# A change to a kernel

A Trainium2 kernel in raw Bass. Each change is traced through the code before it is run; then its result is given, and at the end why.

## The inputs

From the reference program:

~~~python
D_MODEL = 1024
BATCH = 1
SEQ = 256
DEPTH = 2
CHUNK = 64
BLOCK = 128
N_META = 16
PAD_FRONT = BLOCK - N_META
HEAD_DIM = 64
SB_WIDTH = D_MODEL // 2
SB_HEADS = SB_WIDTH // HEAD_DIM
RWKV_WIDTH = D_MODEL // 2
RWKV_HEADS = RWKV_WIDTH // HEAD_DIM
DECAY_RANK = max(32, round(1.8 * D_MODEL ** 0.5 / 32) * 32)
AAA_RANK = max(32, round(1.8 * D_MODEL ** 0.5 / 32) * 32)
MV_RANK = max(32, round(1.3 * D_MODEL ** 0.5 / 32) * 32)
GATE_RANK = max(32, round(0.6 * D_MODEL ** 0.8 / 32) * 32)
RWKV_COLS = 3 * RWKV_WIDTH + DECAY_RANK + AAA_RANK + GATE_RANK
RWKV_SPLITS = (RWKV_WIDTH, RWKV_WIDTH + DECAY_RANK, 2 * RWKV_WIDTH + DECAY_RANK,
               3 * RWKV_WIDTH + DECAY_RANK, 3 * RWKV_WIDTH + DECAY_RANK + AAA_RANK)
RWKV_GN_EPS = 64e-5
SWA_Q_HEADS = 8
SWA_KV_HEADS = 2
SWA_GROUPS = SWA_Q_HEADS // SWA_KV_HEADS
SWA_WIDTH = SWA_Q_HEADS * HEAD_DIM
SWA_KV_WIDTH = SWA_KV_HEADS * HEAD_DIM
WINDOW = 128
WINDOW_CHUNKS = WINDOW // CHUNK
N_BRANCH = 3
~~~

The reference program's inputs, by name, type and shape:

~~~text
x: float32 [1, 256, 1024]
meta_tokens: float32 [16, 1024]
rel_bias: float32 [32, 8]
norm_mix: float32 [2, 1024]
w_in: float32 [2, 1024, 7200]
tshift_mu: float32 [2, 1824]
rwkv_w0: float32 [2, 512]
rwkv_w2: float32 [2, 64, 512]
rwkv_a0: float32 [2, 512]
rwkv_a2: float32 [2, 64, 512]
rwkv_g2: float32 [2, 160, 512]
rwkv_k_k: float32 [2, 512]
rwkv_k_a: float32 [2, 512]
rwkv_r_k: float32 [2, 8, 64]
rwkv_ln_g: float32 [2, 512]
rwkv_ln_b: float32 [2, 512]
vres_mu: float32 [1, 1024]
vres_w1: float32 [1, 1024, 32]
vres_w2: float32 [1, 32, 512]
vres_b: float32 [1, 512]
sinks: float32 [2, 8]
w_proj_a: float32 [2, 512, 1024]
w_proj_b: float32 [2, 512, 1024]
w_proj_c: float32 [2, 512, 1024]
w_out: float32 [2, 1024, 1024]
norm_ffn: float32 [2, 1024]
dense_w_gate: float32 [1, 1024, 3584]
dense_w_up: float32 [1, 1024, 3584]
dense_w_down: float32 [1, 3584, 1024]
moe_router: float32 [1, 1024, 8]
moe_w_gate: float32 [1, 8, 1024, 3584]
moe_w_up: float32 [1, 8, 1024, 3584]
moe_w_down: float32 [1, 8, 3584, 1024]
norm_final: float32 [1024]
~~~

## The kernel

This version passes the check below. Parts that the changes do not touch are left out, as marked.

~~~python
from contextlib import ExitStack
import numpy as np
import concourse.bass as bass
from concourse import mybir
F32 = mybir.dt.float32
F32R = mybir.dt.float32r
I32 = mybir.dt.int32
U32 = mybir.dt.uint32
ALU = mybir.AluOpType
ACT = mybir.ActivationFunctionType
AX = mybir.AxisListType
P = 128
D = 1024
KT = D // P
SEQ, META = 256, 16
T = SEQ + META
DEPTH = 2
HD = 64
HALF = D // 2
NP_ = HALF // P
CH = 64
PADC = 48
TP = T + PADC
NCH = TP // CH
NXC = SEQ // CH
FF = 3584
FG = FF // 512
# ... lines 28 to 32 left out
COL_CQ, COL_CK, COL_GATE = 3360, 3872, 4128
NBUCKET = 32
# ... lines 35 to 40 stand in the diff
QS = HD ** -0.5
# ... lines 42 to 49 left out
PARAM_COLS = {}
# ... lines 51 to 58 left out
PER_LAYER = dict(
# ... lines 60 to 63 left out
    w_mm=3, w_ev=3, w_in=1, v_mm=2, v_ev=2, k_sq=1, k_sum=1, k_rt=1, k_mul=1, b_pr=1, b_sum=1, b_bn=1,
# ... lines 65 to 71 stand in the diff
    rows = lambda w: w.rearrange("(k p) n -> p k n", p=P)
    for l in range(DEPTH):
        wl = rows(w_in[l])
        def cols(name, c0, n):
            out.append((l, name, "k", [(slice(0, 4), 0, n, wl[:, 0:4, c0:c0 + n]),
                                       (slice(4, 8), 0, n, wl[:, 4:8, c0:c0 + n])]))
# ... lines 78 to 84 left out
        cols("Bk", COL_K, 512)
        cols("Bv", COL_V, 512)
# ... lines 87 to 120 stand in the diff
            return ctx.enter_context(nc.sbuf_tensor(name, shape, dt))
        sems = {}
        def S(name):
            if name not in sems:
                sems[name] = ctx.enter_context(nc.semaphore(name))
            return sems[name]
        def at(name, l, i):
            assert 0 <= i < PER_LAYER[name], name
# ... lines 129 to 134 stand in the diff
        wwa = sb("wwa", [P, HALF])
# ... lines 136 to 142 left out
        bias0 = sb("bias0", [P, 4, 80])
# ... lines 144 to 150 stand in the diff
        egc = sb("egc", [P, NP_, NCH])
        state = sb("state", [P, NP_, CH])
        small = sb("small", [P, 64])
        def pinned(name, shape, offset):
            return nc.alloc_sbuf_tensor_at(name, shape, F32R, offset=offset)
        at1 = -(-nc.sbuf_base // 32) * 32
        area1 = sb("area1", [P, 2 * 3 * 2048])
        at2 = -(-nc.sbuf_base // 32) * 32
        area2 = sb("area2", [P, 12544])
        WH = [pinned(f"WH{i}", [P, 2048], at1 + 4 * 2048 * 2 * i) for i in range(3)]
# ... lines 161 to 166 stand in the diff
            return cst[:, o + lo:o + (w if n is None else lo + n)]
# ... lines 168 to 170 left out
        def carve(area, specs):
            got, o = [], 0
            for shape in specs:
                n = int(np.prod(shape))
                v = area[:, o:o + n]
                if len(shape) == 2:
                    v = v.rearrange("p (a b) -> p a b", b=shape[1])
                if len(shape) == 3:
                    v = v.rearrange("p (a b c) -> p a b c", b=shape[1], c=shape[2])
                got.append(v)
                o += n
            assert o <= area.shape[1], (o, area.shape)
            return got
# ... lines 184 to 187 left out
        (Bbd, Kbd, Hbd, VTbd, Vbd, Ubd, Sbd, BT, HT, TT, TI, PW, NTb, M2bd) = carve(area1, [(4, P)] * 14)[:14]
        AA, Vst, Xst, Ust, KR = carve(area1[:, 14 * 512:], [(8, CH), (4, CH), (4, CH), (4, CH), (8, CH)])
# ... lines 190 to 197 stand in the diff
        (_, hnT, MS, MH, SEL, SELT, YE, MR) = carve(
            area2, [(KT, T), (2, D), (512,), (512,), (4, SLOTS), (SEQ,), (D,), (192,)])
# ... lines 200 to 202 left out
        def W(name, s_, l, c, i=0):
# ... lines 204 to 220 left out
        block = ctx.enter_context(nc.Block())
        landed_at = []
        total = [0] * RING
        for i, (_, _, kind, _) in enumerate(chunks):
# ... lines 225 to 228 left out
        for f in range(FG):
# ... lines 230 to 232 left out
            MOE_ORDER.append(("u", f))
        MOE_ORDER.append(("d", FG - 1))
# ... lines 235 to 246 stand in the diff
        def expert_loads(sp, e, n, run):
            for i, (kind, f) in enumerate(MOE_ORDER):
                b = (MOE0 + i) % RING
                w = {"g": mg, "u": mu_, "d": md}[kind]
                if kind == "d":
                    src = w[0, e, 512 * f:512 * f + 512, :].rearrange("(k p) n -> p k n", p=P)
                    dst = ring[b][:, :].rearrange("p (k n) -> p k n", k=4)
                    halves = [(dst[:, 0:2], src[:, 0:2]), (dst[:, 2:4], src[:, 2:4])]
                else:
                    src = w[0, e, :, 512 * f:512 * f + 512].rearrange("(k p) n -> p k n", p=P)
# ... lines 257 to 263 stand in the diff
            if before:
# ... lines 265 to 278 left out
        def _(sp):
# ... lines 280 to 286 stand in the diff
                    elif kind == "w":
                        dst = buf[:, :].rearrange("p (k n) -> p k n", k=4)[:, a, :]
                    elif kind == "c":
                        dst = buf[64 * a:64 * a + 64, :].rearrange("p (k n) -> p k n", k=4)
                    else:
                        dst = buf[:, :].rearrange("p (k j g d) -> p k j g d", k=8, j=4, g=2)[:, :, :, a, :]
                    if kind == "q":
                        for k in range(KT):
                            sp.dma_start(dst[:, k], src[:, k]).then_inc(S(f"landed{i % RING}"), 16)
                    else:
                        sp.dma_start(dst, src).then_inc(S(f"landed{i % RING}"), 16)
            for_all_experts(sp, expert_loads)
            for h in range(2):
                sp.wait_ge(S("out_copied"), 2 * h + 2)
                sp.dma_start(out[0, h * P:(h + 1) * P, :], ostage[:, h, :]).then_inc(S("out_stored"), 16)
# ... lines 302 to 320 stand in the diff
                pe.wait_ge(S("sq_done"), at("sq_done", l, which) if l < DEPTH else 2 * DEPTH + 1)
# ... lines 322 to 324 left out
            def project(l, tiles, n0):
                for i, (w, lo) in enumerate(tiles):
# ... lines 327 to 329 left out
                    bank = i % 8
# ... lines 331 to 334 left out
            def column_tiles(l, name, widths, n0, first):
                buf = k8(chunk(l, name))
                c = 0
                for i, m in enumerate(widths):
# ... lines 339 to 341 left out
                    bank = (first + i) % 8
# ... lines 343 to 357 left out
            for l in range(DEPTH):
# ... lines 359 to 362 left out
                buf = k8(chunk(l, "Av"))
# ... lines 364 to 590 left out
                for p in range(4):
# ... lines 592 to 655 stand in the diff
                    ins = pe.matmul(PS[:, 0, 8 * t:8 * t + 8], xn[:, k, 1 + META + t * P:1 + META + (t + 1) * P],
# ... lines 657 to 668 left out
            pe.matmul(PS[:, 5, 8:16], C("before"), sel(1), start=False, stop=True, skip_group_check=True)
# ... lines 670 to 676 stand in the diff
                    for t in range(2):
# ... lines 678 to 687 stand in the diff
                    ins = pe.transpose(PS[:, 6, q * P:(q + 1) * P], MH[:, q * P:(q + 1) * P], C("ident"))
                ins.then_inc(S("e_ht"), 1)
            def expert_products(pe, e, n, run):
# ... lines 691 to 701 stand in the diff
                            k = 4 * half + i
                            x_, w_ = slice(k * SLOTS, (k + 1) * SLOTS), slice(i * 512, (i + 1) * 512)
                            ins = three_products(o, XGH[:, x_], XGL[:, x_], WH[s_][:, w_], WL[s_][:, w_], k == 0, k == KT - 1)
                    else:
                        if half == 0:
                            pe.wait_ge(S("e_htl"), n * FG + (f + 1))
# ... lines 708 to 727 left out
                for k in range(KT):
                    bank = (2, 3, 6, 7)[k // 2]
# ... lines 730 to 745 left out
        def _(act):
# ... lines 747 to 778 left out
            def toeplitz(dst, head0, r0, rows, unit_step, units, n):
                src = bass.AP(tensor=line.tensor, offset=head0 * CH * LINE + r0,
                              ap=[[LINE - 1, rows], [unit_step * CH * LINE, units], [1, n]])
                act.dma_start(dst, src).then_inc(S("bias_ready"), 16)
            for j2 in range(2):
                rows = slice(64 * j2, 64 * j2 + 64)
                toeplitz(bias0[rows, :, :], j2, LINE_TOP - META, 64, 2, 4, 80)
                toeplitz(biasb[rows, :, :], j2, LINE_TOP - 64, 64, 2, 4, P)
                for c in range(1, NXC):
                    toeplitz(biasm[rows, c - 1, :, :], j2, LINE_TOP - META - 64 * c, 64, 2, 4, META)
# ... lines 789 to 794 stand in the diff
                act.activation(rstd[:, :], rstd[:, :], ACT.Sqrt).then_inc(S("rt_done"), 1)
# ... lines 796 to 806 left out
            for l in range(DEPTH):
# ... lines 808 to 900 left out
                for c in range(NCH):
# ... lines 902 to 933 left out
                    act.activation(kr[:, :, 1, :], R[:, :, cc], ACT.Copy).then_inc(S("r_kr"), 1)
# ... lines 935 to 940 left out
                act.activation(K[:, :, PADC:TP], Y[:, :, PADC:TP], ACT.Square).then_inc(S("n_sq"), 1)
# ... lines 942 to 952 stand in the diff
                end_stage(act, "act")
# ... lines 954 to 965 stand in the diff
                ins = act.activation(hnT[:, t, :].rearrange("p (a b) -> p a b", a=2), PS[:, 1 + 2 * t:3 + 2 * t, :], ACT.Copy)
# ... lines 967 to 970 left out
            def gathered_high(act, wait_for):
                act.wait_ge(S("e_xg"), wait_for)
                act.activation(XGH[:, :].rearrange("p (a b) -> p a b", a=2), PS[:, 2:4, :], ACT.Copy).then_inc(S("e_xgh"), 1)
            def expert_highs(act, e, n, run):
# ... lines 975 to 977 left out
                def hidden_high(f):
                    act.wait_ge(S("e_ht"), n * FG + (f + 1))
                    act.activation(HTH[:, :], PS[:, 6, :], ACT.Copy).then_inc(S("e_hth"), 1)
                def scatter_rows(f):
                    act.wait_ge(S("e_st"), n + 1)
                    act.activation(SELT[:, :], PS[:, 7, 0:SEQ], ACT.Copy).then_inc(S("e_stc"), 1)
                events = {}
# ... lines 985 to 988 left out
                for j in range(HALVES):
                    i, half = j // 2, j % 2
# ... lines 991 to 998 stand in the diff
                act.wait_ge(S("w_used"), used(n, "d", FG - 1))
                act.activation(YE[:, :].rearrange("p (a b) -> p a b", a=2), PS[:, 4:6, :], ACT.Copy).then_inc(S("e_y"), 1)
# ... lines 1001 to 1003 left out
            for t in range(4):
                act.wait_ge(S("out_turned"), t + 1)
                act.activation(ostage[:, t // 2, 512 * (t % 2):512 * (t % 2) + 512], PS[:, 1 + t, :], ACT.Copy).then_inc(S("out_copied"), 1)
        @block.gpsimd
        def _(pool):
# ... lines 1009 to 1014 stand in the diff
                    cc = slice(c * CH, (c + 1) * CH)
# ... lines 1016 to 1021 left out
                    if c:
# ... lines 1023 to 1037 stand in the diff
            def v(ins):
                link(dve, ins, "dve_chain")
            tt = lambda o, a_, b_, op: dve.tensor_tensor(o, a_, b_, op)
# ... lines 1041 to 1046 stand in the diff
                dve.wait_ge(S("rt_done"), 2 * l + which + 1)
                v(dve.reciprocal(rstd[:, :], rstd[:, :]))
# ... lines 1049 to 1052 left out
            for l in range(DEPTH):
# ... lines 1054 to 1058 left out
                for h in range(8):
# ... lines 1060 to 1066 left out
                    if h % 2 == 1:
                        p = h // 2
                        dve.wait_ge(S("ya_done"), at("ya_done", l, p))
                        dve.tensor_copy(yA[:, p, :], PS[:, 4 + p % 2, 0:T]).then_inc(S("ya_copied"), 1)
                end_stage(dve, "dve")
                if l == 0:
                    dve.wait_ge(S("bias_ready"), 16 * 14)
# ... lines 1074 to 1079 stand in the diff
                    for g in range(2):
# ... lines 1081 to 1090 left out
                    o, _ = PARAM_COLS["sink_meta" if meta_q else "sink"]
# ... lines 1092 to 1107 left out
                def mix(X_, rows, mus, sem=None):
                    w = X_.shape[1]
                    d_ = DD[0:rows, 0:w, PADC:TP]
# ... lines 1111 to 1219 left out
                dve.scalar_tensor_tensor(Y[:, :, TR], PS[:, 0:4, 0:T], -1.0 / HD, Y[:, :, TR], ALU.mult, ALU.add).then_inc(S("n_d"), 1)
                dve.wait_ge(S("n_v"), at("n_v", l, 0))
                dve.tensor_scalar(K[:, :, TR], PS[:, 4:8, 0:T], 1.0 / HD, GN_EPS, ALU.mult, ALU.add).then_inc(S("n_e"), 1)
# ... lines 1223 to 1227 left out
                v(ins)
# ... lines 1229 to 1260 stand in the diff
            v(dve.tensor_copy(MR[:, 0:16], PS[:, 0, 0:16]))
# ... lines 1262 to 1267 left out
            dve.memset(small[:, 63:64], 0.0).then_inc(S("q_gap"), 1)
# ... lines 1269 to 1292 left out
            gates = MR[:, 32:48].rearrange("p (t e) -> p t e", t=2)
# ... lines 1294 to 1296 left out
            def expert_hidden(dve, e, n, run):
# ... lines 1298 to 1310 left out
                def hidden(f):
                    dve.wait_ge(S("w_used"), used(n, "u", f))
                    dve.wait_ge(S("e_s"), n * FG + (f + 1))
                    tt(MH[:, :], MS[:, :], PS[:, 2 * (f % 2) + 1, :], ALU.mult).then_inc(S("e_h"), 1)
                def hidden_low(f):
                    dve.wait_ge(S("e_hth"), n * FG + (f + 1))
                    tt(HTL[:, :], PS[:, 6, :], HTH[:, :].bitcast(F32), ALU.subtract).then_inc(S("e_htl"), 1)
                events = {}
                for f in range(FG):
                    at_half(events, "u", f, 1, 2).append((hidden, f))
                    at_half(events, "u", f, 1, 3).append((hidden_low, f))
# ... lines 1322 to 1330 stand in the diff
                dve.wait_ge(S("e_sc"), n + 1)
                halves = lambda x_: x_.rearrange("p (a b) n -> p a b n", b=2)
# ... lines 1333 to 1336 left out
            def gathered_low(wait_for):
                dve.wait_ge(S("e_xgh"), wait_for)
                tt(XGL[:, :].rearrange("p (a b) -> p a b", a=2), PS[:, 2:4, :], XGH[:, :].bitcast(F32).rearrange("p (a b) -> p a b", a=2),
                   ALU.subtract).then_inc(S("e_xgl"), 1)
# ... lines 1341 to 1430 left out
    arrays, args = {}, []
# ... lines 1432 to 1440 left out
~~~

## The check

Each version is built for the chip and then run in the instruction-level simulator with its race detector on. The run must end, and the outputs must be finite and agree with the reference within bounds. A version can fail by a data race, a semaphore race, a deadlock, NaN or inf, wrong values, a read of memory that it has not written, or a refusal by the build. The simulator fills memory that was never written with NaN and refuses most reads of bytes that still belong to an earlier tile.

## Change 1, to the kernel above

~~~diff
--- before.py
+++ after.py
@@ -35,6 +35,7 @@
 LINE = 336
 LINE_TOP = T - 1
 RING = 3
+DENSE_BLOCKS = (range(0, 4), range(4, FG))
 EPS = 1e-6
 GN_EPS = 64e-5
 DECAY_SCALE = -float(np.exp(-0.5))
@@ -65,7 +66,7 @@
     g_done=1, e_done=3, e_used=3,
     r_bd=5, r_kbd=5, r_kr=5, r_open=1,
     n_m=1, n_d=1, n_sq=1, n_v=1, n_e=1, n_s=1,
-    m_g=24, m_p=24, m_s=24, m_acc=24, o_mm=8, o_add=8,
+    m_s=6, m_read=6,
 )
 def weight_chunks(w_in, w_a, w_b, w_c, w_out, dg, du, dd):
     out = []
@@ -87,34 +88,45 @@
         out.append((l, "Bx", "k", [(slice(0, 8), 0, 64, wl[:, :, COL_W:COL_W + 64]),
                                    (slice(0, 8), 64, 224, wl[:, :, COL_A:COL_A + 224])]))
         for b, wp in enumerate((w_a, w_b, w_c)):
+            for h in range(2):
+                cols(f"G{b}{h}", COL_GATE + D * b + 512 * h, 512)
             if b < 2:
                 wr = rows(wp[l])
                 out.append((l, f"P{b}", "w", [(slice(0, 2), 0, 0, wr[:, 0:2, :]), (slice(2, 4), 0, 0, wr[:, 2:4, :])]))
             else:
                 wc = wp[l].rearrange("(g j d) n -> g d j n", g=2, j=4)
                 out.append((l, "P2", "c", [(g, 0, 0, wc[g]) for g in range(2)]))
-            for h in range(2):
-                cols(f"G{b}{h}", COL_GATE + D * b + 512 * h, 512)
         wo = rows(w_out[l])
         for h in range(2):
             out.append((l, f"O{h}", "k", [(slice(0, 4), 0, 512, wo[:, 0:4, 512 * h:512 * h + 512]),
                                           (slice(4, 8), 0, 512, wo[:, 4:8, 512 * h:512 * h + 512])]))
         if l == 0:
-            for f in range(FG):
-                for nm, w in (("DG", dg), ("DU", du)):
-                    wr = rows(w[0])
-                    out.append((l, f"{nm}{f}", "k",
-                                [(slice(0, 4), 0, 512, wr[:, 0:4, 512 * f:512 * f + 512]),
-                                 (slice(4, 8), 0, 512, wr[:, 4:8, 512 * f:512 * f + 512])]))
-            for f in range(FG):
-                wr = rows(dd[0, 512 * f:512 * f + 512, :])
-                out.append((l, f"DD{f}", "w", [(slice(0, 2), 0, 0, wr[:, 0:2, :]), (slice(2, 4), 0, 0, wr[:, 2:4, :])]))
+            for block in DENSE_BLOCKS:
+                for f in block:
+                    for nm, w in (("DG", dg), ("DU", du)):
+                        wr = rows(w[0])
+                        out.append((l, f"{nm}{f}", "k",
+                                    [(slice(0, 4), 0, 512, wr[:, 0:4, 512 * f:512 * f + 512]),
+                                     (slice(4, 8), 0, 512, wr[:, 4:8, 512 * f:512 * f + 512])]))
+                for f in block:
+                    wr = rows(dd[0, 512 * f:512 * f + 512, :])
+                    out.append((l, f"DD{f}", "w", [(slice(0, 2), 0, 0, wr[:, 0:2, :]), (slice(2, 4), 0, 0, wr[:, 2:4, :])]))
     return out
 def build_trunk(nc, x, meta, w_in, w_a, w_b, w_c, w_out, dg, du, dd, router, mg, mu_, md, w2, a2, g2, vw1, vw2,
                 rel_bias, consts, params, out):
     chunks = weight_chunks(w_in, w_a, w_b, w_c, w_out, dg, du, dd)
     position = {(l, n): i for i, (l, n, _, _) in enumerate(chunks)}
     MOE0 = len(chunks)
+    split_half, first_split = {}, {0: None, 1: None, "dense": None}
+    halves = 0
+    for l_, name, _, _ in chunks:
+        if name[0] in "GPOD":
+            stage = "dense" if name[0] == "D" else l_
+            if first_split[stage] is None:
+                first_split[stage] = halves
+            split_half[(l_, name)] = halves
+            halves += 2
+    BASE = halves
     line = nc.dram_tensor("bias_line", (NE, CH, LINE), F32, kind="Internal").ap()
     with ExitStack() as ctx:
         def sb(name, shape, dt=F32):
@@ -129,6 +141,7 @@
             return l * PER_LAYER[name] + i + 1
         ring = [sb(f"ring{i}", [P, 4096]) for i in range(RING)]
         hT = sb("hT", [P, KT, T])
+        at_xn = -(-nc.sbuf_base // 32) * 32
         xn = sb("xn", [P, KT, T + 1])
         cst = sb("cst", [P, NCONST])
         prm = sb("prm", [P, DEPTH, NPARAM])
@@ -144,7 +157,9 @@
         biasb = sb("biasb", [P, 4, P])
         biasm = sb("biasm", [P, 3, 4, META])
         biasq = sb("biasq", [64, 2, META])
+        at_ya = -(-nc.sbuf_base // 32) * 32
         yA = sb("yA", [P, NP_, T])
+        at_yc = -(-nc.sbuf_base // 32) * 32
         yC = sb("yC", [P, NP_, T])
         VF = sb("VF", [P, NP_, TP])
         rstd = sb("rstd", [P, T])
@@ -161,6 +176,13 @@
         WL = [pinned(f"WL{i}", [P, 2048], at1 + 4 * 2048 * (2 * i + 1)) for i in range(3)]
         XGH, XGL, HTH, HTL = [pinned(nm, [P, 1024 if i < 2 else 512], at2 + 4 * o)
                               for i, (nm, o) in enumerate((("XGH", 8448), ("XGL", 9472), ("HTH", 10496), ("HTL", 11008)))]
+        XL = pinned("XL", [P, KT, T + 1], at_xn)
+        YL = [pinned("YL0", [P, NP_, T], at_ya), pinned("YL1", [P, NP_, TP], at2), pinned("YL2", [P, NP_, T], at_yc)]
+        ML, XH = pinned("ML", [P, KT, T], at2 + 4 * 4 * TP), pinned("XH", [P, KT, T], at2 + 4 * (4 * TP + 2 * KT * T + 4 * T))
+        MH_ = XH
+        YH = [pinned(f"YH{b}", [P, NP_, T], at2 + 4 * (4 * TP + 3 * KT * T + 4 * T + b * NP_ * T)) for b in range(3)]
+        FXH = pinned("FXH", [P, KT, T], at2)
+        FHH, FHL = [pinned(nm, [P, 16, T], at2 + 4 * (KT * T + i * 16 * T)) for i, nm in enumerate(("FHH", "FHL"))]
         PS = ctx.enter_context(nc.psum_tensor("PS", [P, 8, 512], F32))
         def C(name, lo=0, n=None):
             o, w = CONST_COLS[name]
@@ -190,8 +212,8 @@
         R, K, V, LW, G, AI, KK, DD, GT = carve(area2, [(4, TP)] * 9)
         (PX,) = carve(area2[:, 9 * 4 * TP:], [(3, TP)])
         Y, BN = LW, G
-        (_, MG, SG, TMP) = carve(area2, [(4, TP), (KT, T), (2, T), (2, T)])
-        (_, HF, SF) = carve(area2, [(KT, T), (28, T), (4, T)])
+        (_, MG, SG, TMP) = carve(area2, [(4, TP), (KT, T), (KT, T), (4, T)])
+        (_, _, HF, SF) = carve(area2, [(KT, T), (16, T), (16, T), (4, T)])
         (SQ,) = carve(area2, [(KT, T)])
         LWG, SV = G, KK
         SQ_v = area2[:, 6 * 4 * TP:6 * 4 * TP + KT * T].rearrange("p (a b) -> p a b", b=T)
@@ -235,12 +257,20 @@
         assert len(MOE_ORDER) % RING == 0
         PER_BUF = len(MOE_ORDER) // RING
         HALVES = 2 * len(MOE_ORDER)
-        AHEAD = 6
         POOL_COLS = 768
         assert HALVES % 3 == 0
         first_half = {key: 2 * i for i, key in enumerate(MOE_ORDER)}
         def used(n, kind, f, half=1):
-            return n * HALVES + (first_half[(kind, f)] + half + 1 + 3)
+            return n * HALVES + (first_half[(kind, f)] + half + 1 + BASE)
+        half_chunk = [name for name in split_half for _ in range(2)]
+        def after_half(events, l, name, half):
+            return events.setdefault(split_half[(l, name)] + half + 2, [])
+        def split_stage(work, first, count, events):
+            for g in range(first, first + count + 2):
+                if g < first + count:
+                    work(g)
+                for do, *args in events.get(g, []):
+                    do(*args)
         def at_half(events, kind, f, half, later):
             events.setdefault(min(first_half[(kind, f)] + half + later, HALVES - 1), [])
             return events[min(first_half[(kind, f)] + half + later, HALVES - 1)]
@@ -257,7 +287,7 @@
                     dst = ring[b][:, :].rearrange("p (k n) -> p k n", k=8)
                     halves = [(dst[:, 0:4], src[:, 0:4]), (dst[:, 4:8], src[:, 4:8])]
                 for lo in ("w_lo_dve", "w_lo_pool"):
-                    sp.wait_ge(S(lo), n * HALVES + (2 * i - 2 * RING + 2 + AHEAD))
+                    sp.wait_ge(S(lo), n * HALVES + (2 * i - 2 * RING + 2 + BASE))
                 for d_, s_ in halves:
                     sp.dma_start(d_, s_).then_inc(S(f"landed{b}"), 16)
         def for_all_experts(eng, body, before=None):
@@ -280,7 +310,12 @@
             for i, (l, name, kind, parts) in enumerate(chunks):
                 buf = ring[i % RING]
                 if i >= RING:
-                    sp.wait_ge(S("chunk_used"), i - RING + 1)
+                    last = chunks[i - RING][:2]
+                    if last in split_half:
+                        for lo in ("w_lo_dve", "w_lo_pool"):
+                            sp.wait_ge(S(lo), split_half[last] + 2)
+                    else:
+                        sp.wait_ge(S("chunk_used"), sum(c[:2] not in split_half for c in chunks[:i - RING + 1]))
                 for a, c0, n, src in parts:
                     if kind == "k":
                         dst = buf[:, :].rearrange("p (k n) -> p k n", k=8)[:, a, c0:c0 + n]
@@ -302,19 +337,46 @@
             sp.wait_ge(S("out_stored"), 32)
         @block.tensor
         def _(pe):
-            used = [0]
             def chunk(l, name):
                 i = position[(l, name)]
-                assert i == used[0], (l, name, i, used[0])
                 pe.wait_ge(S(f"landed{i % RING}"), landed_at[i])
                 return ring[i % RING]
             def release(ins):
                 ins.then_inc(S("chunk_used"), 1)
-                used[0] += 1
             def k8(buf, n=512):
                 return buf[:, :].rearrange("p (k n) -> p k n", k=8)[:, :, 0:n]
             def k4(buf):
                 return buf[:, :].rearrange("p (k n) -> p k n", k=4)
+            def three_products(o, lh, ll, rh, rl, first, last):
+                pe.matmul(o, lh, rh, start=first, stop=False, skip_group_check=True)
+                pe.matmul(o, ll, rh, start=False, stop=False, skip_group_check=True)
+                return pe.matmul(o, lh, rl, start=False, stop=last, skip_group_check=True)
+            def half_ready(g):
+                pe.wait_ge(S("w_lo_dve"), g + 1)
+                pe.wait_ge(S("w_lo_pool"), g + 1)
+                return WH[g % 3], WL[g % 3]
+            def columns_half(l, name, half, bank0, xh, xl, before=None):
+                g = split_half[(l, name)] + half
+                wh, wl = half_ready(g)
+                if before:
+                    before()
+                for dt in range(4):
+                    for i in range(4):
+                        k, c = 4 * half + i, slice(i * 512 + dt * P, i * 512 + dt * P + P)
+                        ins = three_products(PS[:, bank0 + dt, 0:T], wh[:, c], wl[:, c], xh(k), xl(k), k == 0, k == KT - 1)
+                ins.then_inc(S("w_used"), 1)
+            def rows_half(l, name, half, xh, xl, first, last, before=None, mid=None):
+                g = split_half[(l, name)] + half
+                wh, wl = half_ready(g)
+                for d_ in range(KT):
+                    if before:
+                        before(d_)
+                    for i in range(2):
+                        k, c = 2 * half + i, slice(i * D + d_ * P, i * D + d_ * P + P)
+                        ins = three_products(PS[:, d_, 0:T], wh[:, c], wl[:, c], xh(k), xl(k), first and i == 0, last and i == 1)
+                    if mid and d_ == 3:
+                        ins.then_inc(S(mid), 1)
+                ins.then_inc(S("w_used"), 1)
             def spare():
                 return pe.drain()
             def norm(l, which):
@@ -592,64 +654,54 @@
                     ins = pe.matmul(PS[:, 4 + p, 0:T], C("headones"), K[:, p, PADC:TP], start=True, stop=True)
                 ins.then_inc(S("n_v"), 1)
                 end_stage(pe, "pe")
-                ycur = [yA[:, :, :], R[:, :, PADC:TP], yC[:, :, :]]
                 for b in range(3):
-                    wp = k4(chunk(l, f"P{b}"))
-                    i_p = used[0]
-                    used[0] += 1
                     for h in range(2):
-                        i_g = position[(l, f"G{b}{h}")]
-                        pe.wait_ge(S(f"landed{i_g % RING}"), landed_at[i_g])
-                        gb = k8(ring[i_g % RING])
-                        for dt in range(4):
-                            n = b * 8 + h * 4 + dt
-                            if n >= 4:
-                                pe.wait_ge(S("m_acc"), at("m_acc", l, n - 4))
-                            bank = n % 4
-                            for k in range(KT):
-                                ins = pe.matmul(PS[:, bank, 0:T], gb[:, k, dt * P:(dt + 1) * P], xn[:, k, 1:T + 1],
-                                                start=(k == 0), stop=(k == KT - 1))
-                            ins.then_inc(S("m_g"), 1)
-                            for k in range(4):
-                                ins = pe.matmul(PS[:, 4 + bank, 0:T], wp[:, k, (4 * h + dt) * P:(4 * h + dt + 1) * P],
-                                                ycur[b][:, k, :], start=(k == 0), stop=(k == 3))
-                            ins.then_inc(S("m_p"), 1)
-                        if h == 1:
-                            pe.drain().then_inc(S("chunk_used"), 3)
-                            used[0] += 2
-                pe.wait_ge(S("m_acc"), at("m_acc", l, 23))
+                        for half in range(2):
+                            def before():
+                                if b == 0 and h == 0:
+                                    pe.wait_ge(S("x_lo"), 7 * l + half + 1)
+                                elif b and half == 0:
+                                    pe.wait_ge(S("m_read"), at("m_read", l, 2 * (b - 1) + h))
+                            columns_half(l, f"G{b}{h}", half, 4 * h, lambda k: XH[:, k, :], lambda k: XL[:, k, 1:T + 1], before)
+                    pe.wait_ge(S("x_lo"), 7 * l + 3 + b)
+                    y_lo = [YL[0], YL[1][:, :, PADC:TP], YL[2]][b]
+                    for half in range(2):
+                        def before(d_):
+                            if half == 0 and d_ % 4 == 0:
+                                pe.wait_ge(S("m_s"), at("m_s", l, 2 * b + d_ // 4))
+                        rows_half(l, f"P{b}", half, lambda k: YH[b][:, k, :], lambda k: y_lo[:, k, :], half == 0, half == 1, before,
+                                  "m_p" if half else None)
                 for h in range(2):
-                    ob = k8(chunk(l, f"O{h}"))
-                    for dt in range(4):
-                        n = 4 * h + dt
-                        for k in range(KT):
-                            ins = pe.matmul(PS[:, n, 0:T], ob[:, k, dt * P:(dt + 1) * P], MG[:, k, :], start=(k == 0), stop=(k == KT - 1))
-                        ins.then_inc(S("o_mm"), 1)
-                    release(spare())
+                    for half in range(2):
+                        def before():
+                            if h == 0:
+                                pe.wait_ge(S("x_lo"), 7 * l + 6 + half)
+                        columns_half(l, f"O{h}", half, 4 * h, lambda k: MH_[:, k, :], lambda k: ML[:, k, :], before)
                 end_stage(pe, "pe")
                 norm(l, 1)
                 end_stage(pe, "pe")
                 if l == 0:
-                    for f in range(FG):
-                        for j, nm in enumerate(("DG", "DU")):
-                            buf = k8(chunk(l, f"{nm}{f}"))
-                            for i in range(4):
-                                if f:
-                                    pe.wait_ge(S("f_h"), 4 * (f - 1) + i + 1)
-                                for k in range(KT):
-                                    ins = pe.matmul(PS[:, 4 * j + i, 0:T], buf[:, k, i * P:(i + 1) * P], xn[:, k, 1:T + 1],
-                                                    start=(k == 0), stop=(k == KT - 1))
-                                ins.then_inc(S("f_mm"), 1)
-                            release(spare())
-                    pe.wait_ge(S("f_h"), 4 * FG)
-                    for f in range(FG):
-                        buf = k4(chunk(l, f"DD{f}"))
-                        for i in range(4):
-                            for d in range(KT):
-                                ins = pe.matmul(PS[:, d, 0:T], buf[:, i, d * P:(d + 1) * P], HF[:, 4 * f + i, :],
-                                                start=(f == 0 and i == 0), stop=(f == FG - 1 and i == 3))
-                        release(ins if f < FG - 1 else spare())
-                    pe.drain().then_inc(S("f_down"), 1)
+                    for n, block in enumerate(DENSE_BLOCKS):
+                        for f in block:
+                            for j, nm in enumerate(("DG", "DU")):
+                                for half in range(2):
+                                    def before():
+                                        if f == 0 and j == 0:
+                                            pe.wait_ge(S("fx_lo"), half + 1)
+                                        elif half == 0:
+                                            if f:
+                                                pe.wait_ge(S("f_h" if j else "f_s"), f)
+                                            if n and f == block[0]:
+                                                pe.wait_ge(S("f_acc"), 2 * n - 1 + j)
+                                    columns_half(l, f"{nm}{f}", half, 4 * j, lambda k: FXH[:, k, :], lambda k: XL[:, k, 1:T + 1], before)
+                        for f in block:
+                            pe.wait_ge(S("f_lo"), f + 1)
+                            if f == block[0]:
+                                pe.wait_ge(S("f_h"), block[-1] + 1)
+                            for half in range(2):
+                                q0 = 4 * (f - block[0])
+                                rows_half(l, f"DD{f}", half, lambda k: FHH[:, q0 + k, :], lambda k: FHL[:, q0 + k, :],
+                                          f == block[0] and half == 0, f == block[-1] and half == 1)
                     end_stage(pe, "pe")
             for t in range(2):
                 for k in range(KT):
@@ -670,7 +722,6 @@
             pe.matmul(PS[:, 5, 16:24], C("ones"), sel(0), start=True, stop=False, skip_group_check=True)
             pe.matmul(PS[:, 5, 16:24], C("ones"), sel(1), start=False, stop=True, skip_group_check=True).then_inc(S("q_rank"), 1)
             end_stage(pe, "pe")
-            pe.drain().then_inc(S("w_used"), 3)
             def gather(wait_for):
                 pe.wait_ge(S("e_sel"), wait_for)
                 for k in range(KT):
@@ -678,10 +729,6 @@
                         ins = pe.matmul(PS[:, 2 + k // 4, (k % 4) * SLOTS:(k % 4 + 1) * SLOTS], hnT[:, t, k * P:(k + 1) * P],
                                         SEL[:, t, :], start=(t == 0), stop=(t == 1))
                 ins.then_inc(S("e_xg"), 1)
-            def three_products(o, lh, ll, rh, rl, first, last):
-                pe.matmul(o, lh, rh, start=first, stop=False, skip_group_check=True)
-                pe.matmul(o, ll, rh, start=False, stop=False, skip_group_check=True)
-                return pe.matmul(o, lh, rl, start=False, stop=last, skip_group_check=True)
             def turn_hidden(n, f):
                 pe.wait_ge(S("e_h"), n * FG + (f + 1))
                 for q in range(4):
@@ -691,11 +738,11 @@
                 pe.wait_ge(S("e_xgl"), n + run + 1)
                 for j in range(HALVES):
                     kind, f = MOE_ORDER[j // 2]
-                    half, s_ = j % 2, j % 3
+                    half, s_ = j % 2, (BASE + j) % 3
                     if (kind, f, half) == ("g", 1, 0):
                         pe.wait_ge(S("e_free"), n + 1)
-                    pe.wait_ge(S("w_lo_dve"), n * HALVES + (j + 1 + AHEAD))
-                    pe.wait_ge(S("w_lo_pool"), n * HALVES + (j + 1 + AHEAD))
+                    pe.wait_ge(S("w_lo_dve"), n * HALVES + (j + 1 + BASE))
+                    pe.wait_ge(S("w_lo_pool"), n * HALVES + (j + 1 + BASE))
                     if kind in "gu":
                         o = PS[:, 2 * (f % 2) + (kind == "u"), :]
                         for i in range(4):
@@ -789,6 +836,14 @@
             for j in range(4):
                 toeplitz(biasq[16 * j:16 * j + 16, :, :], j, LINE_TOP, META, 4, 2, META)
             end_stage(act, "act")
+            def high_half(g):
+                name = half_chunk[g]
+                b = position[name] % RING
+                if g % 2 == 0:
+                    act.wait_ge(S(f"landed{b}"), landed_at[position[name]])
+                if g >= 3:
+                    act.wait_ge(S("w_used"), g - 2)
+                act.activation(WH[g % 3][:, :], ring[b][:, 2048 * (g % 2):2048 * (g % 2) + 2048], ACT.Copy).then_inc(S("w_hi"), 1)
             def norm(l, which):
                 act.activation(SQ[:, :, :], hT[:, :, :], ACT.Square).then_inc(S("sq_done"), 1)
                 act.wait_ge(S("ms_done"), 2 * l + which + 1)
@@ -942,11 +997,25 @@
                 act.wait_ge(S("n_e"), at("n_e", l, 0))
                 act.activation(K[:, :, PADC:TP], K[:, :, PADC:TP], ACT.Sqrt).then_inc(S("n_s"), 1)
                 end_stage(act, "act")
-                for n in range(24):
-                    act.wait_ge(S("m_g"), at("m_g", l, n))
-                    if n >= 2:
-                        act.wait_ge(S("m_acc"), at("m_acc", l, n - 2))
-                    act.activation(SG[:, n % 2, :], PS[:, n % 4, 0:T], ACT.Sigmoid).then_inc(S("m_s"), 1)
+                act.activation(XH[:, 0:4, :], xn[:, 0:4, 1:T + 1], ACT.Copy).then_inc(S("x_hi"), 1)
+                act.activation(XH[:, 4:8, :], xn[:, 4:8, 1:T + 1], ACT.Copy).then_inc(S("x_hi"), 1)
+                for b, y in enumerate((yA[:, :, :], R[:, :, PADC:TP], yC[:, :, :])):
+                    act.activation(YH[b][:, :, :], y, ACT.Copy).then_inc(S("x_hi"), 1)
+                def gates(b, h):
+                    act.wait_ge(S("w_used"), split_half[(l, f"G{b}{h}")] + 2)
+                    if b:
+                        act.wait_ge(S("m_read"), at("m_read", l, 2 * (b - 1) + h))
+                    act.activation(SG[:, 4 * h:4 * h + 4, :], PS[:, 4 * h:4 * h + 4, 0:T], ACT.Sigmoid).then_inc(S("m_s"), 1)
+                def merged_high(h):
+                    act.wait_ge(S("m_sum"), 2 * l + h + 1)
+                    act.activation(MH_[:, 4 * h:4 * h + 4, :], MG[:, 4 * h:4 * h + 4, :], ACT.Copy).then_inc(S("x_hi"), 1)
+                events = {}
+                for b in range(3):
+                    for h in range(2):
+                        after_half(events, l, f"G{b}{h}", 1).append((gates, b, h))
+                for h in range(2):
+                    after_half(events, l, "P2", 1).append((merged_high, h))
+                split_stage(high_half, first_split[l], 22, events)
                 if l == 0:
                     low_rank(1, lambda d_, s_: act.dma_start(d_, s_).then_inc(S("low_rank1"), 16))
                     act.wait_ge(S("low_rank1"), 64)
@@ -954,12 +1023,22 @@
                 norm(l, 1)
                 end_stage(act, "act")
                 if l == 0:
+                    act.activation(FXH[:, 0:4, :], xn[:, 0:4, 1:T + 1], ACT.Copy).then_inc(S("fx_hi"), 1)
+                    act.activation(FXH[:, 4:8, :], xn[:, 4:8, 1:T + 1], ACT.Copy).then_inc(S("fx_hi"), 1)
+                    def silu(f):
+                        act.wait_ge(S("w_used"), split_half[(0, f"DG{f}")] + 2)
+                        if f:
+                            act.wait_ge(S("f_h"), f)
+                        act.activation(SF[:, :, :], PS[:, 0:4, 0:T], ACT.Silu).then_inc(S("f_s"), 1)
+                    def hidden_high(f):
+                        q = 4 * (f % 4)
+                        act.wait_ge(S("f_h"), f + 1)
+                        act.activation(FHH[:, q:q + 4, :], HF[:, q:q + 4, :], ACT.Copy).then_inc(S("f_hi"), 1)
+                    events = {}
                     for f in range(FG):
-                        for i in range(4):
-                            act.wait_ge(S("f_mm"), 8 * f + i + 1)
-                            if f:
-                                act.wait_ge(S("f_h"), 4 * (f - 1) + i + 1)
-                            act.activation(SF[:, i, :], PS[:, i, 0:T], ACT.Silu).then_inc(S("f_s"), 1)
+                        after_half(events, l, f"DG{f}", 1).append((silu, f))
+                        after_half(events, l, f"DU{f}", 1).append((hidden_high, f))
+                    split_stage(high_half, first_split["dense"], 6 * FG, events)
                     end_stage(act, "act")
             act.wait_ge(S("q_turn"), 1)
             for t in range(2):
@@ -991,8 +1070,8 @@
                     b = (MOE0 + i) % RING
                     if half == 0:
                         act.wait_ge(S(f"landed{b}"), n * (32 * PER_BUF) + (landed_moe0[b] + 32 * (i // RING + 1)))
-                    act.wait_ge(S("w_used"), n * HALVES + (j + 1))
-                    act.activation(WH[j % 3][:, :], ring[b][:, 2048 * half:2048 * half + 2048], ACT.Copy).then_inc(S("w_hi"), 1)
+                    act.wait_ge(S("w_used"), n * HALVES + (j - 2 + BASE))
+                    act.activation(WH[(BASE + j) % 3][:, :], ring[b][:, 2048 * half:2048 * half + 2048], ACT.Copy).then_inc(S("w_hi"), 1)
                     for do, f in events.get(j, []):
                         do(f)
                 gathered_high(act, n + run + 2)
@@ -1009,6 +1088,11 @@
             mask4 = bc(C("bd").rearrange("p (a b) -> p a b", a=2), [P, 4, 2, CH], 1)
             def block_diagonal(o, src):
                 return pool.tensor_tensor(o[:, :, :].rearrange("p a (b c) -> p a b c", b=2), bc(src, [P, 4, 2, CH], 2), mask4, ALU.mult)
+            c0 = 2048 - POOL_COLS
+            def low_half(g):
+                pool.wait_ge(S("w_hi"), g + 1)
+                pool.tensor_tensor(WL[g % 3][:, c0:2048], ring[position[half_chunk[g]] % RING][:, 2048 * (g % 2) + c0:2048 * (g % 2) + 2048],
+                                   WH[g % 3][:, c0:2048].bitcast(F32), ALU.subtract).then_inc(S("w_lo_pool"), 1)
             for l in range(DEPTH):
                 pool.wait_ge(S("r_open"), at("r_open", l, 0))
                 for c in range(NCH):
@@ -1023,15 +1107,15 @@
                         for s_ in range(2):
                             pool.wait_ge(*W("x", s_, l, c - 1))
                     block_diagonal(Kbd, KK[:, :, cc]).then_inc(S("r_kbd"), 1)
-            pool.wait_ge(S("w_lo_dve"), AHEAD)
-            pool.drain().then_inc(S("w_lo_pool"), AHEAD)
+                split_stage(low_half, first_split[l], 22, {})
+                if l == 0:
+                    split_stage(low_half, first_split["dense"], 6 * FG, {})
             def expert_lows(pool, e, n, run):
                 for j in range(HALVES):
                     i, half = j // 2, j % 2
-                    c0 = 2048 - POOL_COLS
-                    pool.wait_ge(S("w_hi"), n * HALVES + (j + 1))
-                    pool.tensor_tensor(WL[j % 3][:, c0:2048], ring[(MOE0 + i) % RING][:, 2048 * half + c0:2048 * half + 2048],
-                                       WH[j % 3][:, c0:2048].bitcast(F32), ALU.subtract).then_inc(S("w_lo_pool"), 1)
+                    pool.wait_ge(S("w_hi"), n * HALVES + (j + 1 + BASE))
+                    pool.tensor_tensor(WL[(BASE + j) % 3][:, c0:2048], ring[(MOE0 + i) % RING][:, 2048 * half + c0:2048 * half + 2048],
+                                       WH[(BASE + j) % 3][:, c0:2048].bitcast(F32), ALU.subtract).then_inc(S("w_lo_pool"), 1)
             for_all_experts(pool, expert_lows)
         @block.vector
         def _(dve):
@@ -1041,6 +1125,11 @@
             dve.memset(xn[:, :, 0:1], 0.0)
             v(dve.memset(egc[:, :, :], 0.0))
             end_stage(dve, "dve")
+            lows = 2048 - POOL_COLS
+            def low_half(g):
+                dve.wait_ge(S("w_hi"), g + 1)
+                tt(WL[g % 3][:, 0:lows], ring[position[half_chunk[g]] % RING][:, 2048 * (g % 2):2048 * (g % 2) + lows],
+                   WH[g % 3][:, 0:lows].bitcast(F32), ALU.subtract).then_inc(S("w_lo_dve"), 1)
             def norm(l, which, gain):
                 dve.wait_ge(S("sum_done"), 2 * l + which + 1)
                 dve.tensor_scalar(rstd[:, :], PS[:, 0, 0:T], 1.0 / D, EPS, ALU.mult, ALU.add).then_inc(S("ms_done"), 1)
@@ -1074,6 +1163,7 @@
                 for u in range(5):
                     meta_q = u == 4
                     if meta_q and l == DEPTH - 1:
+                        dve.memset(yC[:, :, 0:META], 0.0)
                         break
                     m, w, n = (64, 2, META) if meta_q else (P, 4, 80 if u == 0 else 144)
                     dve.wait_ge(S("c_z"), at("c_z", l, u))
@@ -1229,32 +1319,75 @@
                 v(tt(Y[:, :, TR], Y[:, :, TR], BN[:, :, TR], ALU.add))
                 v(tt(R[:, :, TR], Y[:, :, TR], GT[:, :, TR], ALU.mult))
                 end_stage(dve, "dve")
-                for n in range(24):
-                    d_ = n % 8
-                    dve.wait_ge(S("m_p"), at("m_p", l, n))
-                    dve.wait_ge(S("m_s"), at("m_s", l, n))
-                    if n < 8:
-                        tt(MG[:, d_, :], SG[:, n % 2, :], PS[:, 4 + n % 4, 0:T], ALU.mult).then_inc(S("m_acc"), 1)
+                ins = None
+                for i in range(2):
+                    dve.wait_ge(S("x_hi"), 7 * l + i + 1)
+                    q = slice(4 * i, 4 * i + 4)
+                    tt(XL[:, q, 1:T + 1], xn[:, q, 1:T + 1], XH[:, q, :].bitcast(F32), ALU.subtract).then_inc(S("x_lo"), 1)
+                for g in range(3):
+                    low_half(first_split[l] + g)
+                for b, (lo, y) in enumerate(((YL[0][:, :, :], yA[:, :, :]), (YL[1][:, :, TR], R[:, :, TR]), (YL[2][:, :, :], yC[:, :, :]))):
+                    dve.wait_ge(S("x_hi"), 7 * l + 3 + b)
+                    tt(lo, y, YH[b][:, :, :].bitcast(F32), ALU.subtract).then_inc(S("x_lo"), 1)
+                def gated(b, h):
+                    q = slice(4 * h, 4 * h + 4)
+                    if h == 0:
+                        dve.wait_ge(S("m_p"), 3 * l + b + 1)
                     else:
-                        v(tt(TMP[:, n % 2, :], SG[:, n % 2, :], PS[:, 4 + n % 4, 0:T], ALU.mult))
-                        tt(MG[:, d_, :], MG[:, d_, :], TMP[:, n % 2, :], ALU.add).then_inc(S("m_acc"), 1)
-                for n in range(8):
-                    dve.wait_ge(S("o_mm"), at("o_mm", l, n))
-                    ins = tt(hT[:, n, :], hT[:, n, :], PS[:, n, 0:T], ALU.add)
-                v(ins)
+                        dve.wait_ge(S("w_used"), split_half[(l, f"P{b}")] + 2)
+                    dst = TMP[:, :, :] if b else MG[:, q, :]
+                    tt(dst, SG[:, q, :], PS[:, q, 0:T], ALU.mult).then_inc(S("m_read"), 1)
+                    dve.wait_ge(S("m_read"), at("m_read", l, 2 * b + h))
+                    if b:
+                        v(tt(MG[:, q, :], MG[:, q, :], TMP[:, :, :], ALU.add))
+                    if b == 2:
+                        dve.memset(small[:, 55:56], 0.0).then_inc(S("m_sum"), 1)
+                def merged_low(h):
+                    q = slice(4 * h, 4 * h + 4)
+                    dve.wait_ge(S("x_hi"), 7 * l + 6 + h)
+                    tt(ML[:, q, :], MG[:, q, :], MH_[:, q, :].bitcast(F32), ALU.subtract).then_inc(S("x_lo"), 1)
+                def residual(h):
+                    q = slice(4 * h, 4 * h + 4)
+                    dve.wait_ge(S("w_used"), split_half[(l, f"O{h}")] + 2)
+                    v(tt(hT[:, q, :], hT[:, q, :], PS[:, q, 0:T], ALU.add))
+                events = {}
+                for b in range(3):
+                    for h in range(2):
+                        after_half(events, l, f"P{b}", 1).append((gated, b, h))
+                        if b == 2:
+                            after_half(events, l, f"P{b}", 1).append((merged_low, h))
+                for h in range(2):
+                    after_half(events, l, f"O{h}", 1).append((residual, h))
+                split_stage(lambda g: low_half(g) if g >= first_split[l] + 3 else None, first_split[l], 22, events)
                 end_stage(dve, "dve")
-                if l == DEPTH - 1:
-                    dve.drain().then_inc(S("w_lo_dve"), AHEAD)
                 v(norm(l, 1, "norm_ffn"))
                 end_stage(dve, "dve")
                 if l == 0:
+                    for i in range(2):
+                        dve.wait_ge(S("fx_hi"), i + 1)
+                        q = slice(4 * i, 4 * i + 4)
+                        tt(XL[:, q, 1:T + 1], xn[:, q, 1:T + 1], FXH[:, q, :].bitcast(F32), ALU.subtract).then_inc(S("fx_lo"), 1)
+                    def hidden(f):
+                        dve.wait_ge(S("w_used"), split_half[(0, f"DU{f}")] + 2)
+                        dve.wait_ge(S("f_s"), f + 1)
+                        q = 4 * (f % 4)
+                        tt(HF[:, q:q + 4, :], SF[:, :, :], PS[:, 4:8, 0:T], ALU.mult).then_inc(S("f_h"), 1)
+                    def hidden_low(f):
+                        q = 4 * (f % 4)
+                        dve.wait_ge(S("f_hi"), f + 1)
+                        tt(FHL[:, q:q + 4, :], HF[:, q:q + 4, :], FHH[:, q:q + 4, :].bitcast(F32), ALU.subtract).then_inc(S("f_lo"), 1)
+                    def down(last, h):
+                        q = slice(4 * h, 4 * h + 4)
+                        dve.wait_ge(S("w_used"), split_half[(0, f"DD{last}")] + 2)
+                        tt(hT[:, q, :], hT[:, q, :], PS[:, q, 0:T], ALU.add).then_inc(S("f_acc"), 1)
+                    events = {}
                     for f in range(FG):
-                        for i in range(4):
-                            dve.wait_ge(S("f_mm"), 8 * f + 4 + i + 1)
-                            dve.wait_ge(S("f_s"), 4 * f + i + 1)
-                            tt(HF[:, 4 * f + i, :], SF[:, i, :], PS[:, 4 + i, 0:T], ALU.mult).then_inc(S("f_h"), 1)
-                    dve.wait_ge(S("f_down"), 1)
-                    v(tt(hT[:, :, :], hT[:, :, :], PS[:, :, 0:T], ALU.add))
+                        after_half(events, l, f"DU{f}", 1).append((hidden, f))
+                        after_half(events, l, f"DU{f}", 1).append((hidden_low, f))
+                    for block in DENSE_BLOCKS:
+                        for h in range(2):
+                            after_half(events, l, f"DD{block[-1]}", 1).append((down, block[-1], h))
+                    split_stage(low_half, first_split["dense"], 6 * FG, events)
                     end_stage(dve, "dve")
             dve.wait_ge(S("q_log"), 1)
             idx = MR[:, 96:112].bitcast(U32)
@@ -1322,9 +1455,9 @@
                 lows = 2048 - POOL_COLS
                 for j in range(HALVES):
                     i, half = j // 2, j % 2
-                    dve.wait_ge(S("w_hi"), n * HALVES + (j + 1))
-                    tt(WL[j % 3][:, 0:lows], ring[(MOE0 + i) % RING][:, 2048 * half:2048 * half + lows],
-                       WH[j % 3][:, 0:lows].bitcast(F32), ALU.subtract).then_inc(S("w_lo_dve"), 1)
+                    dve.wait_ge(S("w_hi"), n * HALVES + (j + 1 + BASE))
+                    tt(WL[(BASE + j) % 3][:, 0:lows], ring[(MOE0 + i) % RING][:, 2048 * half:2048 * half + lows],
+                       WH[(BASE + j) % 3][:, 0:lows].bitcast(F32), ALU.subtract).then_inc(S("w_lo_dve"), 1)
                     for do, f in events.get(j, []):
                         do(f)
                 gathered_low(n + run + 2)
~~~

### Trace

1. Hunks in order.
- Constants: `DENSE_BLOCKS`, `m_s=6`, `m_read=6`.
- `weight_chunks`: G before P; DG/DU/DD per block.
- `split_half`, `first_split`, `BASE`.
- Pinned F32R names `XL`, `YL`, `ML`, `XH`, `YH`, `FXH`, `FHH`, `FHL`; new carves of `area2`.
- `used`, `split_stage`; expert waits use `BASE`.
- SP waits on `w_lo_*` or `chunk_used`.
- PE: `columns_half`, `rows_half`, merge and dense loops, `w_used` drain removed.
- ACT: `high_half`, `gates`, `merged_high`, `silu`, `hidden_high`.
- Pool and DVE: `low_half`; DVE `yC` memset, `gated`, `residual`, `hidden`, `down`; `AHEAD` drains removed.

2. Half numbers. Layer 0: G00 0, G01 2, P0 4, G10 6, G11 8, P1 10, G20 12, G21 14, P2 16, O0 18, O1 20; 22 halves. Dense: DG0 22, DU0 24, DG3 34, DU3 36, DD0 38, DD3 44, DG4 46, DU6 56, DD6 62; 42 = `6 * FG`. Layer 1 covers 64 to 85, so `BASE` = 86. `half_chunk` holds `(l, name)` keys, which index `position`.

3. Space in `area2` (12544 words, T=272, TP=320). Merge: `R`/`YL1` 0–1280, `MG`/`ML` 1280–3456, `SG` 3456–5632, `TMP` 5632–6720, `XH` 6720–8896, `YH` 8896–12160. Dense: `FXH` 0–2176, `FHH` 2176–6528, `HF`/`FHL` 6528–10880, `SF` 10880–11968. Everything fits, the only overlaps are the in-place pairs, and no tensor is newly allocated.

4. Slot rotation. Can `high_half(g)` overwrite `WH[g % 3]` while PE reads half g−3? It waits `w_used >= g - 2`, raised by the last matmul of half g−3; the Trainium skill (PSUM — Partial Sum Buffer) states that matmuls complete in program order. `WL` writers wait `w_hi >= g + 1`, which follows. PE waits for both lows. SP refills a split buffer at `split_half[last] + 2` on both lows, after both halves have been read by all three engines. `chunk_used` now counts only unsplit chunks, matching `release`.

5. Experts. At j=0 ACT waits `w_used >= 84` and writes slot 86 % 3 = 2, last read at half 83, which raises the count to 84. SP at i=0 waits for 82; buffer `MOE0 % 3` held P2 of layer 1 (halves 80, 81). `used` gives 86 + index + 1. The removed drains supplied 3 and 6 as head starts; real increments now supply them. `for_all_experts` is left out.

6. Merge, cycle test. Events fire at chunk start + 3. `gates(0,0)` at 3 needs `w_used` 2. `gates(0,1)` at 5 follows `high_half(5)` (needs 3) and needs 4; both come from G halves, whose `x_lo` waits are 1, 2 and which also wait for both lows. P0 needs `x_lo` 3, issued after `low_half` 0–2, and `m_s` 1, 2. G10 needs `m_read` 1: `gated(0,0)` at 7 follows `low_half(7)`, which needs `w_hi` 8, hence `w_used` 5, from half 4. At 19, `high_half(19)` needs 17; DVE then runs `gated(2,0)`, `m_sum` 1, ACT gives `x_hi` 6, DVE `x_lo` 6, and O0 starts. `residual(1)` fires at 23, inside `range(0, 24)`. Each of `x_hi`, `x_lo` counts 2+3+2 = 7 per layer. No cycle forms.

7. Merge, PSUM and `SG`. `gates(b,0)` reads banks 0–3 while G·1 writes 4–7. `rows_half` waits `m_s` at `d_` 0 and 4 before writing those banks. `gated(b,0)` reads 0–3 after `m_p`, raised at `d_ == 3` of half 1, while PE writes 4–7. It has no `m_s` wait of its own; PE's `m_s` wait precedes `m_p`, which orders the `SG` read. O0 writes 0–3 after `x_lo` 6; O1 writes 4–7 after PE passed `x_lo` 7 in O0 half 1, which follows `gated(2,1)`. `gates` rewrites `SG` after `m_read`. Each bank holds one group, with `start` at its first matmul only.

8. Neighbours on DVE. The product into `TMP` is followed by a wait on its own `m_read`; the add is wrapped in `v`, whose `link` is left out. `merged_high` overwrites `XH`; the last PE read is G21 (half 15), ordered through `m_p`, `m_sum`. The second ACT copy reads `xn[:, 4:8]` while DVE writes `XL[:, 0:4]`: disjoint bytes.

9. Dense. `silu(0)` at 25 needs `w_used` 24. DG1 waits `f_s` 1, DU1 `f_h` 1. `hidden(0)` at 27 needs `w_hi` 28, issued before `hidden_high(0)` blocks on `f_h`. DD0 waits `f_h` 4: `hidden(3)` at 39 needs `w_hi` 40, hence `w_used` 37, from half 36. `down` at 47 needs `w_hi` 48, hence 45, then 46; DG4 waits `f_acc` 1, DU4 `f_acc` 2. `hidden(4)` writes `HF[:, 0:4]` over `FHL` after `w_used` 50, past DD0–DD3. `4 * (f % 4)` equals `q0` for f = 4, 5, 6. The second `down` reads `hT` after `f_acc`, PE, `w_used` 64. The last `down` is no longer wrapped in `v`; `end_stage` follows and its lines are left out.

10. Who writes before the first read. `XL` columns 1..272 are written before `x_lo`; PE reads only those. Column 0 of `xn` is not written as `XL`. `norm` is expected to rewrite `xn[:, :, 1:T+1]`; those lines are left out. `yA` is rewritten over `0:T` in each layer. In layer 1 the meta columns of `yC` would hold `YL2` bytes; `dve.memset(yC[:, :, 0:META], 0.0)` rewrites them under `yC` before the copy into `YH[2]`, several stages later. `MG` is written whole by `gated(0, h)`. `WH`/`WL` now overwrite `area1` before layer 1; whether every `area1` view is rewritten per layer stands in omitted lines.

11. Operand legality. Pool touches SBUF only. Each DVE instruction has at most one PSUM input. Matmul output is 272 columns, within a bank. Both matmul operands are F32R and written as F32R. `XL[:, k, 1:T + 1]` starts one word into a 273-word row, aligned to its element size as the Trainium skill (SBUF — State Buffer) requires; of a stricter rule for float32r operands the Trainium skill does not say.

12. Values. Weight word layouts agree: `i * 512 + dt * P` within a half for kind "k", `i * D + d_ * P` for "w" and "c". The three products drop only low × low. The local name `block` in the engine functions does not rebind the outer one.

13. Weighing. No printed line gives a cycle, an unordered access or a stale read. The riskiest new access is the read of `yC` in layer 1 after `YL2` took its bytes, closed by the added memset; next is the `SG` read in `gated`, closed by PE's `m_s` wait ahead of `m_p`. What remains open is the odd-word start of the F32R operand `XL`, the reuse of `area1`, and the unwrapped last `down`. The forecast is a pass.

Verdict before the run: it passes the check (chance of passing: 60 in 100).

### Result

The version passed the check.

## Why change 1 passed

A near version read memory that it had not written, or went out of bounds:

~~~text
RuntimeError: Attempt to read data for sbuf tensor yC (id: 26) accessed memory that's potentially conflicting with
  - YL2_62 (line 170, 
~~~

From that version to this one:

~~~diff
--- before.py
+++ after.py
@@ -1164,4 +1164,5 @@
                     meta_q = u == 4
                     if meta_q and l == DEPTH - 1:
+                        dve.memset(yC[:, :, 0:META], 0.0)
                         break
                     m, w, n = (64, 2, META) if meta_q else (P, 4, 80 if u == 0 else 144)
~~~

The weak place is the in-place split of `yC`. `pinned("YL2", [P, NP_, T], at_yc)` lies on the bytes of `yC`. In layer 0, `tt(lo, y, YH[b][:, :, :].bitcast(F32), ALU.subtract)` writes all 272 columns as `YL2`.

In layer 1, `if meta_q and l == DEPTH - 1:` leaves the loop at `u == 4`, before that trip's body, which likely writes columns `0:META` (those lines are left out). The merge still reads `yC[:, :, :]` whole.

The deciding rule comes from the check and the message, not from a skill page: the simulator refuses most reads of bytes last written under another tensor's name until they are rewritten under the name being read. The near version lacked `dve.memset(yC[:, :, 0:META], 0.0)`, and its message names this pair, `yC` against `YL2_62`. It names no instruction. The reader is likely `act.activation(YH[b][:, :, :], y, ACT.Copy)` at b = 2, the first printed read, since the DVE subtraction waits for its `x_hi`.

The memset returns those 16 columns to `yC`. The kernel before the change also read `yC[:, :, :]` whole, but `YL2` did not exist there, so the columns still held layer 0's `yC`. On a chip the near version would likely have read finite residuals in meta columns; not run.

The trace in hindsight. Step 10 decided it: it tied the layer 1 read of `yC` to `YL2` and closed it with the memset, the pair that the near version's message names.

Step 3 is false in "no tensor is newly allocated": twelve are, by `pinned` (`XL`, three `YL`, `ML`, `XH`, three `YH`, `FXH`, `FHH`, `FHL`), over existing bytes. Its word ranges, the half numbers, `BASE` = 86 and the semaphore values recount correctly.

Steps 5, 8, 9 and 10 rested on left-out lines: `for_all_experts`, `link`, `end_stage`, `norm`, the `area1` writers. The pass settles, for the build and the simulator only, the odd-word start of `XL`, the reuse of `area1` and the unwrapped last `down`.

To carry over. When a change pins a second name over a buffer that a later loop trip reads again under the first name, check that every column of that read which was written under the second name is rewritten under the first name before the read, above all where a `break` skips a writer on the last layer.
